# A change to a kernel

A Trainium2 kernel in raw Bass. Each change is traced through the code before it is run; then its result is given, and at the end why.

## The inputs

From the reference program:

~~~python
D_MODEL = 1024
BATCH = 1
SEQ = 1024
DEPTH = 2
DEC_BATCH = 1
DEC_SEQ = 64
PAST_LEN = 512
CHUNK = 64
WIDTH_A = 512
WIDTH_B = 512
MIX_WIDTH = WIDTH_A + WIDTH_B
SSM_GROUP_CH = 16
SSM_GROUPS = WIDTH_A // SSM_GROUP_CH
SSM_STATE = 64
POOL_WINDOWS = (2, 4, 8, 16)
POOL_GROUPS = len(POOL_WINDOWS)
POOL_GROUP_CH = WIDTH_B // POOL_GROUPS
POOL_HIST = max(POOL_WINDOWS) - 1
D_FF = 4 * D_MODEL
RMS_EPS = 1e-5
DT_MIN = 1e-3
DT_MAX = 1e-1
kernel_name = "s5_pool_hybrid_stream_step"
_drawn_inputs = setup_inputs
def setup_inputs(seed: int = 0) -> dict:
    key = jax.random.key(seed)
    ks = jax.random.split(key, 24)
    f32 = jnp.float32
    nrm = lambda k, s, sc: jax.random.normal(k, s, f32) * sc
    n_idx = jnp.arange(SSM_STATE, dtype=f32)
    lam_re = -0.5 + 0.01 * jax.random.normal(ks[5], (DEPTH, SSM_GROUPS, SSM_STATE), f32)
    lam_im = math.pi * n_idx[None, None, :] + 0.01 * jax.random.normal(ks[6], (DEPTH, SSM_GROUPS, SSM_STATE), f32)
    log_dt = jax.random.uniform(ks[7], (DEPTH, SSM_GROUPS), f32, math.log(DT_MIN), math.log(DT_MAX))
    return {
        "x_prompt": nrm(ks[0], (BATCH, SEQ, D_MODEL), 1.0),
        "x_sample": nrm(ks[1], (DEC_BATCH, DEC_SEQ, D_MODEL), 1.0),
        "state_ssm_re": nrm(ks[2], (DEPTH, DEC_BATCH, SSM_GROUPS, SSM_STATE), 0.1),
        "state_ssm_im": nrm(ks[3], (DEPTH, DEC_BATCH, SSM_GROUPS, SSM_STATE), 0.1),
        "state_pool": nrm(ks[4], (DEPTH, DEC_BATCH, POOL_HIST, WIDTH_B), 1.0),
        "g_mix": 1.0 + nrm(ks[8], (DEPTH, D_MODEL), 0.02),
        "g_ffn": 1.0 + nrm(ks[9], (DEPTH, D_MODEL), 0.02),
        "w_in": nrm(ks[10], (DEPTH, D_MODEL, MIX_WIDTH), D_MODEL ** -0.5),
        "ssm_lambda_re": lam_re,
        "ssm_lambda_im": lam_im,
        "ssm_log_dt": log_dt,
        "ssm_b_re": nrm(ks[11], (DEPTH, SSM_GROUPS, SSM_STATE, SSM_GROUP_CH), (2 * SSM_GROUP_CH) ** -0.5),
        "ssm_b_im": nrm(ks[12], (DEPTH, SSM_GROUPS, SSM_STATE, SSM_GROUP_CH), (2 * SSM_GROUP_CH) ** -0.5),
        "ssm_c_re": nrm(ks[13], (DEPTH, SSM_GROUPS, SSM_GROUP_CH, SSM_STATE), (2 * SSM_STATE) ** -0.5),
        "ssm_c_im": nrm(ks[14], (DEPTH, SSM_GROUPS, SSM_GROUP_CH, SSM_STATE), (2 * SSM_STATE) ** -0.5),
        "ssm_d": nrm(ks[15], (DEPTH, WIDTH_A), 1.0),
        "w_glu": nrm(ks[16], (DEPTH, WIDTH_A, WIDTH_A), WIDTH_A ** -0.5),
        "w_pool": nrm(ks[17], (DEPTH, POOL_GROUPS, POOL_GROUP_CH, POOL_GROUP_CH), POOL_GROUP_CH ** -0.5),
        "pool_scale": 1.0 + nrm(ks[18], (DEPTH, WIDTH_B), 0.05),
        "w_out": nrm(ks[19], (DEPTH, MIX_WIDTH, D_MODEL), MIX_WIDTH ** -0.5),
        "w_ff1": nrm(ks[20], (DEPTH, D_MODEL, D_FF), D_MODEL ** -0.5),
        "w_ff2": nrm(ks[21], (DEPTH, D_FF, D_MODEL), D_FF ** -0.5),
        "g_final": 1.0 + nrm(ks[22], (D_MODEL,), 0.02),
    }
def setup_inputs(seed=0):
    import zlib
    import numpy as np
    out = dict(_drawn_inputs(seed))
    spreads = {}
    factors = {'ssm_lambda_re': 3.14, 'ssm_c_re': 3.127, 'ssm_c_im': 3.169, 'g_final': 2.815}
    for name, (base, spread) in spreads.items():
        noise = np.random.default_rng([zlib.crc32(name.encode()), seed]).standard_normal(out[name].shape)
        drawn = base * np.exp(spread * noise) if base else spread * noise
        out[name] = __import__('jax').numpy.asarray(drawn.astype(out[name].dtype))
    for name, factor in factors.items():
        out[name] = (out[name] * factor).astype(out[name].dtype)
    return out
~~~

## The kernel

This version passes the check below. Parts that the changes do not touch are left out, as marked.

~~~python
from contextlib import ExitStack
import numpy as np
import concourse.bass as bass
from concourse import mybir
F32 = mybir.dt.float32
F32R = mybir.dt.float32r
ALU = mybir.AluOpType
ACT = mybir.ActivationFunctionType
P = 128
DM = 1024
LAYERS = 2
SEQ, DSEQ = 1024, 64
BLK = 8
JP, JS = SEQ // BLK, DSEQ // BLK
J = JP + JS
JW = J + 1
T = BLK * J
TB = -(-T // 128)
KD = DM // P
KA = 4
DFF = 4 * DM
GROUPS, CH, ST = 32, 16, 64
GP = GROUPS // 2
EPS = 1e-5
CHUNKS = ((0, 3), (3, 6), (6, 8))
WIDE = 3 * J
B_WIN, B_WOB, B_GLU, B_WOA, B_FF = 0, 8, 12, 14, 18
FFC = DFF // P // KD
NC = 2 * FFC
# ... lines 30 to 36 stand in the diff
    starts, ends, at = [], [], 0
    for l in range(LAYERS):
        at += before
        sizes = [seven if cc in SEVEN[l] else usual for cc in range(NC)]
        starts.append([at + sum(sizes[:cc]) for cc in range(NC)])
        at += sum(sizes)
        ends.append(at)
    return starts, ends
FF_BLOCK, BLOCK_ENDS = chunk_starts(B_FF, 2 * KA, KA)
FF_TILE, TILE_ENDS = chunk_starts(T_FF, KA + KD, KA)
FF_USUAL, USUAL_ENDS = chunk_starts(0, 1, 0)
FF_SEVEN, SEVEN_ENDS = chunk_starts(0, 0, 1)
LAYER_BLOCK, BLOCKS = (0, BLOCK_ENDS[0]), BLOCK_ENDS[-1]
LAYER_TILE = (0, TILE_ENDS[0])
N_HIDDEN = KA * USUAL_ENDS[-1]
NM = 17
C_LRE, C_LIM, C_LDT = 0, 16, 32
C_M = 48
C_BRE = C_M + NM * GP
C_BIM, C_CRE, C_CIM = C_BRE + 256, C_BRE + 512, C_BRE + 768
C_ID = C_BRE + 1024
C_HIST = C_ID + 128
C_RC = C_HIST + 64
NPP = C_RC + 64
L_FFN, L_NEXT, L_SCALE, NLP = 0, 8, 16, 20
D_D, D_INIT, ND = 0, 32, 64
TWO_PI = 6.283185307179586
C1 = 6.28125
C2 = 0.00193500518798828125
C3 = TWO_PI - C1 - C2
MAGIC = 12582912.0
KERNEL_AFTER = {3: 0, 4: 1, 6: 2, 7: 3}
def small_numbers():
    order = []
    def sums(phase):
        order.extend(("sum", phase, c) for c in range(3))
    def turns(l, q):
        order.extend(("turn", l, q, ri) for ri in range(2))
    def kernels(l, q):
        order.extend(("kernel", l, q, gl) for gl in range(2))
    def drives(l, q):
        order.extend(("drive", l, 4 * q + g) for g in range(4))
# ... lines 79 to 82 left out
    for t in range(2, 8):
        if 3 <= t < 7:
            drives(0, t - 3)
        if t < 6:
            turns(0, t - 2)
        if t in KERNEL_AFTER:
            kernels(0, KERNEL_AFTER[t])
# ... lines 90 to 96 left out
    for q in range(4):
        turns(1, q)
        kernels(1, q)
# ... lines 100 to 108 left out
def hybrid_trunk(nc, x_in, w_blocks, w_pool, prep_in, gain0, layer_in, dstate_in,
                 y_out, pool_out, ssm_out):
    x_hist = nc.dram_tensor("x_kept", (KD, P, T), F32, kind="Internal").ap()
    ua_dram = nc.dram_tensor("ua_dram", (KA * P, BLK, J), F32, kind="Internal").ap()
    ya_dram = nc.dram_tensor("ya_dram", (KA, P, 8, J), F32, kind="Internal").ap()
    bt_dram = nc.dram_tensor("bt_dram", (P, GP, 2, P), F32, kind="Internal").ap()
    rot_dram = nc.dram_tensor("rot_dram", (P, 4 * GP // 2 * J), F32, kind="Internal").ap()
    cy_dram = nc.dram_tensor("cy_dram", (LAYERS, P, GP, 2, P), F32, kind="Internal").ap()
    k_dram = nc.dram_tensor("k_dram", (LAYERS, CH, GROUPS, 240), F32, kind="Internal").ap()
    SM = small_numbers()
    with ExitStack() as ctx:
# ... lines 120 to 143 left out
        cy = at("carry_weights", 2 * H, [P, GP, 2, P])
# ... lines 145 to 158 left out
        bt_all = at("drive_weights", E + 4352, [P, GP, 2, P])
# ... lines 160 to 165 left out
        class Prep:
            def __init__(self, l):
# ... lines 168 to 199 left out
                self.mag, self.th, self.k, self.r, self.s = (
                    at(f"prep_{n}_{l}", z + 272 * i, [P, NM, GP])
                    for i, n in enumerate(("mag", "phase", "turns", "reduced", "sine")))
# ... lines 203 to 335 left out
        def w_parts(b):
            if b >= BLOCKS - 2:
                return whi_last[:, b % 2, :], wlo_last[:, b % 2, :]
            turns = sum(FF_BLOCK[l][cc] + KA <= b for l in range(LAYERS) for cc in SEVEN[l])
            return whi[:, (b + turns) % 2, :], wlo[:, (b + turns) % 2, :]
        def ring(w_part, g):
            return w_part[:, g % 4 // 2, 512 * (g % 2):512 * (g % 2) + 512]
        def part_of_raw(i):
            return raw[:, i // 2, 512 * (i % 2):512 * (i % 2) + 512]
        def group_source(q, i):
            return (part_of_raw(0), part_of_raw(1), part_of_raw(2), part_of_raw(3),
                    extra[:, 0, :], extra[:, 2, :], extra[:, 1 + 2 * q, :])[i]
        def operand_at(i):
            src, h = ((tr, 0), (tr, 0), (tr, 0), (ts, 1), (tr, 1), (ts, 0), (tr, 0))[i]
            return src[:, h * HALF:(h + 1) * HALF]
        def banks(n):
            first = (0, 6, 2, 4)[n % 4]
            return acc[:, first:first + 2, 0:PART]
        def in_parts(flat):
            return flat.rearrange("p (h n) -> p h n", h=2)
        def group_drained(eng, g):
            eng.wait_ge(group_hi, g + 1)
            eng.wait_ge(group_lo[g % 4], 16 * (g // 4 + 1))
        def prepared(eng):
            eng.wait_ge(rot_out, 16)
            eng.wait_ge(bt_out, 64)
            eng.wait_ge(cy_out, 256)
            eng.wait_ge(k_out, 512)
        def last_tile(i):
            c, m = divmod(i, KD)
            a, b = CHUNKS[c]
            return c, m, slice(a * J, b * J), ps[i % 6 // 3][:, i % 3, 0:(b - a) * J]
        def folded(slot, half):
            return slot.rearrange("p (n k m) -> p k n m", n=2, k=KA)[:, 2 * half:2 * half + 2]
# ... lines 370 to 376 stand in the diff
            r = prep_of[l].rot if nh == 2 else prep_of[l].rot[:, h:h + 1]
            t0, t1 = (tmp[:, i, 0:nh * 8 * n].rearrange("p (h g j) -> p h g j", h=nh, j=n) for i in range(2))
            fr, fi = (r[:, :, i, :, n - 1:n].broadcast_to([P, nh, 8, n]) for i in range(2))
            sr, si = (r[:, :, i, :, 0:n] for i in range(2))
            for ri, (a, b, op) in enumerate(((sr, si, ALU.subtract), (si, sr, ALU.add))):
                step.wait()
                tt(t0, a, fr, ALU.mult)
                tt(t1, b, fi, ALU.mult)
                step.wait()
                tt(r[:, :, ri, :, n:2 * n], t0, t1, op)
        def first_rotations(step, copy, tt, l, sizes, tmp):
            d = prep_of[l]
            step.wait()
            for i in range(2):
                copy(d.rot[:, :, i, :, 0:1], d.phase[:, i, :].rearrange("p (h g) -> p h g", h=2).unsqueeze(3))
            for n in sizes:
                doubled(step, tt, l, n, slice(0, 2), tmp)
        block = ctx.enter_context(nc.Block())
        @block.sync
        def _(sp):
            def fetch(b):
                l = int(b >= LAYER_BLOCK[1])
                n = b - LAYER_BLOCK[l]
                if b > 1:
                    sp.wait_ge(wlo_made, b - 1)
                if n < B_FF:
                    sp.dma_start(raw[:, b % 2, :], w_blocks[l * NB + n]).then_inc(raw_landed[b % 2], 16)
                    return
                cc = max(c for c in range(NC) if FF_BLOCK[l][c] <= b)
                n = b - FF_BLOCK[l][cc]
                o = l * NB + B_FF + 16 * (cc // 2)
                if n < KA:
                    if n < 2 and cc - 1 in SEVEN[l]:
                        z = FF_SEVEN[l][cc - 1]
# ... lines 411 to 477 left out
            for l in range(LAYERS):
# ... lines 479 to 499 left out
                for b in range(LB + B_FF + 2, BLOCK_ENDS[l] + 2):
                    if b < BLOCKS:
                        fetch(b)
                    for cc in SEVEN[l]:
# ... lines 504 to 526 left out
        def _(pe):
# ... lines 528 to 571 left out
            def turns(l, q):
                d = prep_of[l]
                pe.wait_ge(x_quart, l * 4 + q + 1)
                for ri in range(2):
                    out = small_at(SM["turn", l, q, ri])
                    for g in range(4):
                        mm = pe.transpose(out[:, g * P:(g + 1) * P],
                                          d.xq[:, ri, g, :, :].rearrange("p t c -> p (t c)"),
                                          d.pp[:, C_ID:C_ID + P])
                    mm.then_inc(small_done, 1)
            def kernels(l, q):
                d = prep_of[l]
                pe.wait_ge(y_quart, l * 4 + q + 1)
                outs = [small_at(SM["kernel", l, q, gl]) for gl in range(2)]
                for ri, b in enumerate((d.bbr, d.bbi)):
                    for g in range(4):
                        for gl in range(2):
                            rows = slice(ST * gl, ST * gl + ST)
                            mm = pe.matmul(outs[gl][32 * g:32 * g + CH, 0:P], b[rows, 4 * q + g, :],
                                           d.yq[rows, ri, g, 0:BLK, :].rearrange("p t c -> p (t c)"),
                                           start=(ri == 0), stop=(ri == 1))
                            if g == 3 and ri == 1:
                                mm.then_inc(small_done, 1)
            def drives(l, q):
                pe.wait_ge(ublk_in[q], 16 * BLK * (l + 1))
                if l == 0:
                    pe.wait_ge(small_free, SM["turn", 0, q, 1] + 1 + 2)
                elif q == 0:
                    pe.wait_ge(bt_in, 16)
                for g in range(4):
                    n = SM["drive", l, 4 * q + g]
# ... lines 603 to 610 left out
            def seven_products(l, cc):
                z = FF_SEVEN[l][cc]
                for n in range(N_READ):
# ... lines 614 to 619 left out
                    elif n == 1:
                        pe.wait_ge(small_free, SM[(("kernel", 1, 3, 1), ("sum", 3, 2))[l]] + 1 + 2)
# ... lines 622 to 636 left out
            for l in range(LAYERS):
# ... lines 638 to 672 left out
                for t in range(0 if l else 2, KD):
# ... lines 674 to 687 left out
                    if l == 0:
                        if 3 <= t < 7:
                            drives(0, t - 3)
                        if 2 <= t < 6:
                            turns(0, t - 2)
                        if t in KERNEL_AFTER:
                            kernels(0, KERNEL_AFTER[t])
                        if t == 5:
                            mixes()
                    elif 2 <= t < 6:
# ... lines 698 to 721 left out
                def carry(q):
# ... lines 723 to 741 left out
                if l == 0:
# ... lines 743 to 747 left out
                    carry(0)
# ... lines 749 to 752 left out
                    carry(1)
                    wob(6)
                    carry(2)
                    carry(3)
                    wob(7)
                else:
                    first_wobs()
                    first_wobs_end()
                    carry(0)
                    pe.wait_ge(carry_free, GP + 4)
                    fold(2)
                    wob(2)
                    carry(1)
                    wob(3)
                    pe.wait_ge(carry_free, GP + 8)
                    fold(3)
                    wob(4)
                    carry(2)
                    wob(5)
                    carry(3)
                    wob(6)
                    wob(7)
                block_at(LB + B_GLU)
                for n in range(2):
                    tile_at(LT + T_GLU + n)
                    for k in range(KA - 1):
                        if n == 0:
                            pe.wait_ge(zlo_made, l * KA + k + 1)
                        products(n, LB + B_GLU, KA * n + k, k, zhi, zlo, k == 0, False)
                pe.wait_ge(zlo_made, l * KA + KA)
                for n in range(2):
                    products(n, LB + B_GLU, KA * n + KA - 1, KA - 1, zhi, zlo, False, True).then_inc(tile_done, 1)
                for n in range(2, KA):
                    half_tile(B_GLU, T_GLU, n, zhi, zlo)
                block_at(LB + B_WOA)
                for n in range(2):
                    tile_at(LT + T_WOA + n)
                    for k in range(KA - 1):
                        if n == 0:
                            pe.wait_ge(ya_made, l * KA + k + 1)
                        products(n, LB + B_WOA, KA * n + k, k, yah, yal, k == 0, False)
                pe.wait_ge(ya_made, l * KA + KA)
                for n in range(2):
# ... lines 796 to 801 stand in the diff
                        def ready(k):
                            if cc == 0 and m == 0:
                                pe.wait_ge(h_made, l * 16 + 8 + k + 1)
                            if cc == 0 and m == 1 and k == 2:
                                sum_part(2 * l + 1, 2)
                        n = ff1_tile(l, cc, m)
                        tile_at(n)
                        if m < 2 and cc - 1 in SEVEN[l]:
                            pe.wait_ge(seven_read, N_READ * FF_SEVEN[l][cc] - 1 + m)
                        block_at(ff_block(l, cc, m))
                        product(n % 2, ff_block(l, cc, m), 0, KD, hhi, hlo, ready)
# ... lines 813 to 820 stand in the diff
                    if l == LAYERS - 1 and cc == NC - 1:
                        break
                    n = ff2_tile(l, cc, 0)
                    block_at(ff_block(l, cc, KA))
                    for m in range(2):
                        tile_at(n + m)
                        for k in range(KA - 1):
                            if m == 0:
                                pe.wait_ge(hid_made, KA * FF_USUAL[l][cc] + k + 1)
                            products((n + m) % 2, ff_block(l, cc, KA), KA * m + k, k, ghi, glo, k == 0, False)
                    pe.wait_ge(hid_made, KA * FF_USUAL[l][cc] + KA)
                    for m in range(2):
                        products((n + m) % 2, ff_block(l, cc, KA), KA * m + KA - 1, KA - 1, ghi, glo, False, True).then_inc(tile_done, 1)
                    for m in range(2, KD):
                        if m % 2 == 0:
# ... lines 836 to 848 stand in the diff
                pe.wait_ge(sq_added, 21 + 7 * (c + 1))
                pe.matmul(out[:, 0:(b - a) * J], ones[:, :], rms[:, a * J:b * J],
                          start=True, stop=True).then_inc(small_done, 1)
            def last_products(i, ks):
                _, m, cols, out = last_tile(i)
                wh, wl = w_parts(ff_block(1, NC - 1, KA + m // 2))
                for k in ks:
                    lhs = slice((KA * (m % 2) + k) * P, (KA * (m % 2) + k + 1) * P)
                    for n, (wt, xt) in enumerate(((wh, ghi), (wh, glo), (wl, ghi))):
                        mm = pe.matmul(out, wt[:, lhs], xt[:, k, cols],
                                       start=(k == 0 and n == 0), stop=(k == KA - 1 and n == 2))
                return mm
            tile_at(ff2_tile(1, NC - 1, 0))
            for i in range(4):
                if i % 2 == 0:
                    block_at(ff_block(1, NC - 1, KA + i // 2))
                if i == 3:
                    tile_at(ff2_tile(1, NC - 1, 1))
                for k in range(KA - 1):
                    if i == 0:
                        pe.wait_ge(hid_made, N_HIDDEN - KA + k + 1)
                    last_products(i, (k,))
            pe.wait_ge(hid_made, N_HIDDEN)
            for i in range(4):
                last_products(i, (KA - 1,)).then_inc(last_done, 1)
            for i in range(4, 3 * KD):
                if i >= 6:
                    pe.wait_ge(last_free, i - 5)
                if i < KD and i % 2 == 0:
                    block_at(ff_block(1, NC - 1, KA + i // 2))
                last_products(i, range(KA)).then_inc(last_done, 1)
                if i >= KD and i % KD == 1:
                    last_sum(i // KD - 1)
            last_sum(2)
        @block.scalar
        def _(act):
# ... lines 885 to 934 left out
            def turns(l, q):
                d = prep_of[l]
                if l == 0 and q:
                    act.wait_ge(small_done, SM["drive", 0, 4 * q - 1] + 1)
                if l:
                    if q == 0:
                        act.wait_ge(rot_out, 16)
                    else:
                        act.wait_ge(bt_out, 16 * q)
                for ri in range(2):
                    n = SM["turn", l, q, ri]
                    act.wait_ge(small_done, n + 1)
                    act.activation(d.bt[:, :, ri, :], sm[n % 2][:, :].rearrange("p (g n) -> p g n", n=P),
                                   ACT.Copy).then_inc(small_free, 1)
            def kernels(l, q):
                d = prep_of[l]
                if l * 4 + q:
                    act.wait_ge(k_out, 64 * (l * 4 + q))
                if l == 0 and q == 0:
                    act.wait_ge(ua_out, 16 * KA)
                for gl in range(2):
                    n = SM["kernel", l, q, gl]
                    act.wait_ge(small_done, n + 1)
                    act.activation(d.kst[:, gl, :], sm[n % 2][:, 0:P], ACT.Copy).then_inc(small_free, 1)
            def drives(l, q):
                if l == 0 and q == 0:
                    act.wait_ge(first_rot, 1)
                for g in range(4 * q, 4 * q + 4):
                    n = SM["drive", l, g]
# ... lines 964 to 995 left out
                act.activation(d.mag[:, :, :], d.mag[:, :, :], ACT.Exp).then_inc(prep_a, 1)
                act.activation(d.s[:, :, :], d.r[:, :, :], ACT.Sin).then_inc(prep_a, 1)
                act.activation(d.k[:, :, :], d.r[:, :, :], ACT.Sin, scale=0.5).then_inc(prep_a, 1)
            def group_ready(l, cc, n):
                z = FF_SEVEN[l][cc]
                q, i = divmod(n, 7)
                if n < 4:
                    act.wait_ge(tile_done, ff1_tile(l, cc, 2 + n // 2) + 1)
                else:
                    act.wait_ge(seven_done, N_READ * z + 2 * (n - 4) + 2)
                if i in (0, 5, 6):
                    act.wait_ge(quarter_in[(0, 1, 3)[(0, 5, 6).index(i)]], 32 * (2 * z + q + 1))
                else:
                    act.wait_ge(quarter_summed, N_SUM * z + 4 * q + {4: 1, 1: 2, 2: 3, 3: 4}[i])
            def minus_high(l, cc, n):
                group_ready(l, cc, n)
                act.activation(ring(wlo, N_GROUP * FF_SEVEN[l][cc] + n), group_source(*divmod(n, 7)), ACT.Copy,
                               scale=-1.0).then_inc(group_minus, 1)
            def high(l, cc, n):
                act.activation(ring(whi, N_GROUP * FF_SEVEN[l][cc] + n), group_source(*divmod(n, 7)),
                               ACT.Copy).then_inc(group_hi, 1)
            def seven_hidden(l, cc):
                z = FF_SEVEN[l][cc]
                def squares(m):
                    act.wait_ge(tile_free, ff1_tile(l, cc, m) + 1 + 2)
                    for h in (1, 0):
                        part = (tr, ts)[m % 2][:, h * HALF:(h + 1) * HALF]
                        act.activation(part, part, ACT.Square).then_inc(half_squared, 1)
                def operand(j, i):
                    if i in (1, 2, 4, 6):
                        act.wait_ge(operand_summed, N_SUM * z + 4 * j + {1: 1, 2: 2, 4: 3, 6: 4}[i])
                    elif i == 0:
                        act.wait_ge(half_squared, N_SUM * z + 4 * j + 2)
                    else:
                        act.wait_ge(half_squared, N_SUM * z + 4 * j + 4)
# ... lines 1031 to 1036 stand in the diff
                    operand(j, 1)
                    if j:
                        for n in range(2):
                            minus_high(l, cc, n)
                            high(l, cc, n)
                        minus_high(l, cc, 2)
                        high(l, cc, 2)
                    squares(2 * j + 1)
                    if j == 0:
                        ahead(ff_block(l, cc, 3), ff1_tile(l, cc, 1))
                        for i in range(2, 7):
                            operand(j, i)
                minus_high(l, cc, 3)
                operand(1, 2)
                minus_high(l, cc, 4)
                operand(1, 3)
                high(l, cc, 3)
                operand(1, 4)
                high(l, cc, 4)
                operand(1, 5)
                operand(1, 6)
                for n in range(5, N_GROUP):
                    minus_high(l, cc, n)
                    high(l, cc, n)
                for n in range(2):
                    act.wait_ge(seven_done, N_READ * z + 24 + 4 * n)
                    split_hi(ff_block(l, cc + 1, n))
            for m in range(KD):
                act.dma_start(x[:, m, :], x_in[m]).then_inc(x_in_s[m], 16)
            act.wait_ge(const_in, 16)
            def first_high(m):
                act.wait_ge(x_in_s[m], 16)
                act.activation(hhi[:, m, :], x[:, m, :], ACT.Copy, scale=g0[:, m:m + 1]).then_inc(hhi_made, 1)
            def first_square(m):
                if m > 2:
# ... lines 1072 to 1092 left out
            for l in range(LAYERS):
# ... lines 1094 to 1100 left out
                for t in range(KD):
# ... lines 1102 to 1114 left out
                    if l == 0:
                        if 3 <= t < 7:
                            drives(0, t - 3)
                        if 2 <= t < 6:
                            turns(0, t - 2)
                        if t in KERNEL_AFTER:
                            kernels(0, KERNEL_AFTER[t])
# ... lines 1122 to 1173 left out
                    gelus(0)
                    carried(2)
                    gelus(1)
                    carried(3)
                else:
                    decays(1, 3)
                    carried(0)
                    wob_ahead(0)
                    carried(1)
                    wob_ahead(1)
                    gelus(0)
                    carried(2)
                    gelus(1)
                    wob_ahead(2)
                    carried(3)
                act.wait_ge(st_v, l * 4 + 4)
                z(0)
                gelus(2)
                z(1)
                z(2)
                gelus(3)
                z(3)
                wob_ahead(3)
                for m in range(KA):
                    act.wait_ge(tile_done, LT + T_GLU + m + 1)
                    for pt_, out in halves(ps[m % 2], (tr, ts)[m % 2][:, :]):
                        ins = act.activation(out, pt_, ACT.Sigmoid)
                    ins.then_inc(tile_free, 1)
                    if m % 2:
                        ahead(LB + B_GLU + m // 2 + 2, LT + T_GLU + m)
                    act.wait_ge(glu_made, l * KA + m + 1)
                    act.activation(yah[:, m, :], ya[:, m, :], ACT.Copy).then_inc(yah_made, 1)
                for m in range(KD):
                    act.wait_ge(tile_free, LT + T_WOA + m + 1 + 2)
# ... lines 1208 to 1213 stand in the diff
                        seven_hidden(l, cc)
                        continue
                    for m in range(KA):
                        n = ff1_tile(l, cc, m)
                        ends = l == LAYERS - 1 and cc == NC - 1 and m == KA - 1
                        if ends:
                            ahead(ff_block(l, cc, m) + 2, n)
                        act.wait_ge(tile_free, n + 1 + 2)
                        act.activation(ghi[:, m, :], tr[:, :], ACT.Square).then_inc(ghi_made, 1)
                        if not ends:
                            ahead(ff_block(l, cc, m) + 2, n)
                        if l == 0:
                            if cc == 0 and m == 1:
# ... lines 1227 to 1234 stand in the diff
                        n = ff2_tile(l, cc, m)
                        if cc == NC - 1:
                            act.wait_ge(tile_free, n + 1 + 2)
# ... lines 1238 to 1250 stand in the diff
                act.wait_ge(small_done, n + 1)
                act.activation(rms[:, a * J:b * J], sm[n % 2][:, 0:(b - a) * J], ACT.Sqrt,
                               scale=1.0 / DM, bias=eps_col[:, :]).then_inc(small_free, 1)
            for j in range(2):
                ahead(ff_block(1, NC - 1, KA + 2 + j), ff1_tile(1, NC - 1, KA - 1))
            for i in range(3 * KD):
                c, m, cols, _ = last_tile(i)
                act.wait_ge(last_free, i + 1)
                if m > 2:
                    act.wait_ge(sq_added, 21 + 7 * c + m - 2)
                act.activation(((tr, ts)[m % 2] if m else rms)[:, cols], x[:, m, cols], ACT.Square).then_inc(sq_made, 1)
                if c and m == 1:
                    last_roots(c - 1)
            last_roots(2)
            act.wait_ge(y_out_s, 16 * KD)
            act.wait_ge(hist_out_s, 16 * LAYERS)
            act.wait_ge(fin_out, 16 * LAYERS)
        @block.vector
        def _(v):
            step = Steps(v, dve)
            v.sem_inc(tile_free, 2)
            def tt(out, a, b, op):
                step(v.tensor_tensor(out, a, b, op))
            def copy(out, a):
                step(v.tensor_copy(out, a))
            def ttw(out, a, b, op):
                step.wait()
                tt(out, a, b, op)
            def split_lo(b):
                if b < BLOCKS:
                    v.wait_ge(whi_made, b + 1)
                    hi, lo = w_parts(b)
                    v.tensor_tensor(lo, raw[:, b % 2, :], f32(hi), ALU.subtract).then_inc(wlo_made, 1)
            def low_h(m, n, gain):
# ... lines 1285 to 1464 left out
            def rotations(l, piece, tmp=None):
# ... lines 1466 to 1469 left out
                elif piece == 1:
# ... lines 1471 to 1484 left out
            def drive_weights(l, q):
                d = prep_of[l]
                if q:
                    v.wait_ge(small_done, SM["turn", l, q - 1, 1] + 1)
                if l and q == 0:
                    v.wait_ge(rot_out, 16)
                pr, pi = (t[:, 0:BLK, 4 * q:4 * q + 4].rearrange("p m g -> p g m").unsqueeze(3)
                          .broadcast_to([P, 4, BLK, CH]) for t in (d.pwr, d.pwi))
                br, bi = (t[:, 4 * q:4 * q + 4, :].unsqueeze(2).broadcast_to([P, 4, BLK, CH]) for t in (d.bbr, d.bbi))
                t0, t1 = (d.pt[:, i, 0:512].rearrange("p (g m c) -> p g m c", m=BLK, c=CH) for i in range(2))
                step.wait()
                tt(t0, pr, br, ALU.mult)
                tt(t1, pi, bi, ALU.mult)
                step.wait()
                tt(d.xq[:, 0, :, :, :], t0, t1, ALU.subtract)
                step.wait()
                tt(t0, pr, bi, ALU.mult)
                tt(t1, pi, br, ALU.mult)
                step.wait()
                v.tensor_tensor(d.xq[:, 1, :, :, :], t0, t1, ALU.add).then_inc(x_quart, 1)
                v.wait_ge(x_quart, l * 4 + q + 1)
            def carry_weights(l, q):
                d = prep_of[l]
                if q:
                    v.wait_ge(small_done, SM["kernel", l, q - 1, 1] + 1)
                    v.wait_ge(cy_out, 32 * (l * 4 + q))
                cr = d.pp[:, C_CRE:C_CRE + 256].rearrange("p (g c) -> p g c", c=CH)
                ci = d.pp[:, C_CIM:C_CIM + 256].rearrange("p (g c) -> p g c", c=CH)
                pr, pi = (t[:, BLK:2 * BLK + 1, 4 * q:4 * q + 4].rearrange("p m g -> p g m").unsqueeze(3)
                          .broadcast_to([P, 4, BLK + 1, CH]) for t in (d.pwr, d.pwi))
                t0, t1 = (d.pt[:, i, :].rearrange("p (g m c) -> p g m c", m=BLK + 1, c=CH) for i in range(2))
                ab = [[t[:, 4 * q:4 * q + 4, :].unsqueeze(2).broadcast_to([P, 4, BLK + 1, CH]) for t in pair]
                      for pair in ((cr, ci), (d.nci, cr))]
                step.wait()
                tt(t0, pr, ab[0][0], ALU.mult)
                tt(t1, pi, ab[0][1], ALU.mult)
                step.wait()
                tt(d.yq[:, 0, :, :, :], t0, t1, ALU.subtract)
                step.wait()
                tt(t0, pr, ab[1][0], ALU.mult)
                tt(t1, pi, ab[1][1], ALU.mult)
                step.wait()
                v.tensor_tensor(d.yq[:, 1, :, :, :], t0, t1, ALU.subtract).then_inc(y_quart, 1)
                v.wait_ge(y_quart, l * 4 + q + 1)
# ... lines 1529 to 1562 left out
            def pre(l, q, tmp=scratch):
                v.wait_ge(small_free, SM["drive", l, 4 * q + 3] + 1 + 2)
# ... lines 1565 to 1613 left out
            for l in range(LAYERS):
# ... lines 1615 to 1628 left out
                def win_b(t):
                    k = KD - 1 - t
                    v.wait_ge(tile_done, LT + t + 1)
                    if l == 0 and t == KD - 1:
                        v.wait_ge(small_done, SM["turn", 0, 3, 1] + 1)
# ... lines 1634 to 1670 left out
                if l == 0:
                    drive_weights(0, 0)
# ... lines 1673 to 1676 left out
                    carry_weights(0, 0)
                    drive_weights(0, 1)
# ... lines 1679 to 1682 left out
                    drive_weights(0, 2)
                    split_lo(5)
                    carry_weights(0, 1)
# ... lines 1686 to 1688 left out
                    drive_weights(0, 3)
# ... lines 1690 to 1692 left out
                    carry_weights(0, 2)
# ... lines 1694 to 1696 left out
                    carry_weights(0, 3)
# ... lines 1698 to 1751 left out
                    pooled_low(2)
                    pooled(1, 0)
                    pooled_low(3)
                    split_lo(LB + 9)
                    post(1, 2)
                    wob(0)
                    wob(1)
                    pre(1, 3, late)
                    split_lo(LB + 10)
                    scan(1, 3)
                    wob(2)
                    post(1, 3)
                    wob(3)
                    wob(4)
                    split_lo(LB + 11)
                    wob(5)
                    wob(6)
                for q in range(KA):
                    v.wait_ge(z_made, l * KA + q + 1)
                    v.tensor_tensor(zlo[:, q, :], ya[:, q, :], f32(zhi[:, q, :]), ALU.subtract).then_inc(zlo_made, 1)
                wob(KD - 1)
                split_lo(LB + B_WOB + 3 + 2)
                for m in range(KA):
                    v.wait_ge(tile_free, LT + T_GLU + m + 1 + 2)
                    v.tensor_tensor(ya[:, m, :], ya[:, m, :], (tr, ts)[m % 2][:, :], ALU.mult).then_inc(glu_made, 1)
                    if m % 2:
                        split_lo(LB + B_GLU + m // 2 + 2)
                    v.wait_ge(yah_made, l * KA + m + 1)
                    v.tensor_tensor(yal[:, m, :], ya[:, m, :], f32(yah[:, m, :]), ALU.subtract).then_inc(ya_made, 1)
                for m in range(KD):
                    add_to_x(LT + T_WOA + m, m)
                    if m:
                        low_h(m - 1, l * 16 + 8 + m - 1, lp[:, L_FFN:L_FFN + KD])
                    if m % 2 and m < KD - 1:
# ... lines 1786 to 1791 stand in the diff
                        seven_chunk(l, cc)
                        continue
                    for m in range(KA):
                        n = ff1_tile(l, cc, m)
                        v.wait_ge(tile_done, n + 1)
                        for pt_, out, r in halves(ps[n % 2], tr[:, :], (rms[:, :],)):
                            ins = v.scalar_tensor_tensor(out, pt_, 0.0, r, ALU.max, ALU.mult)
                        ins.then_inc(tile_free, 1)
                        v.wait_ge(tile_free, n + 1 + 2)
                        ends = l == LAYERS - 1 and cc == NC - 1 and m == KA - 1
                        if ends:
                            split_lo(ff_block(l, cc, m) + 2)
                        v.tensor_tensor(ts[:, :], tr[:, :], tr[:, :], ALU.mult).then_inc(sq_v, 1)
                        if not ends:
                            split_lo(ff_block(l, cc, m) + 2)
                        h = KA * FF_USUAL[l][cc] + m + 1
                        v.wait_ge(sq_v, h)
                        v.wait_ge(ghi_made, h)
                        v.tensor_tensor(glo[:, m, :], ts[:, :], f32(ghi[:, m, :]), ALU.subtract).then_inc(hid_made, 1)
                        if l == 0:
                            if cc == 0 and m == 1:
# ... lines 1813 to 1823 stand in the diff
                    for m in range(KD):
                        n = ff2_tile(l, cc, m)
                        add_to_x(n, m)
                        if turning and m:
                            low_h(m - 1, l * 16 + 16 + m - 1, lp[:, L_NEXT:L_NEXT + KD])
                        if turning and m == KD - 1:
                            low_h(m, l * 16 + 16 + m, lp[:, L_NEXT:L_NEXT + KD])
                        if m % 2:
# ... lines 1832 to 1842 stand in the diff
                v.reciprocal(rms[:, a * J:b * J], rms[:, a * J:b * J]).then_inc(rstd, 1)
                v.wait_ge(rstd, 12 + c + 1)
            def outputs(c, first, last):
                a, b = CHUNKS[c]
                for m in range(first, last):
                    v.scalar_tensor_tensor(x[:, m, a * J:b * J], x[:, m, a * J:b * J], lp[:, L_NEXT + m:L_NEXT + m + 1],
                                           rms[:, a * J:b * J], ALU.mult, ALU.mult).then_inc(y_made, 1)
            for j in range(2):
                split_lo(ff_block(1, NC - 1, KA + 2 + j))
            def last_square(m):
                a, b = CHUNKS[2]
                v.wait_ge(sq_made, 32 + 2 * KD + m + 1)
                if m > 1:
                    v.wait_ge(sq_added, 21 + 7 * 2 + m - 1)
                v.tensor_tensor(rms[:, a * J:b * J], rms[:, a * J:b * J], (tr, ts)[m % 2][:, a * J:b * J],
                                ALU.add).then_inc(sq_added, 1)
            for i in range(3 * KD):
                c, m, cols, out = last_tile(i)
                v.wait_ge(last_done, i + 1)
                v.tensor_tensor(x[:, m, cols], out, x[:, m, cols], ALU.add).then_inc(last_free, 1)
                if c == 2 and m > 1:
                    last_square(m - 1)
                if c and m == 1:
                    last_inverse(c - 1)
                if c and m > 2:
                    ends = (0, 1, 3, 5, 6, 8)
                    outputs(c - 1, ends[m - 3], ends[m - 2] if c == 1 or m < KD - 1 else ends[m - 2] - 1)
            last_square(KD - 1)
            outputs(1, KD - 1, KD)
            last_inverse(2)
            outputs(2, 0, KD)
        @block.gpsimd
        def _(pool):
            def add_squares(phase):
                for m in range(1, KD):
# ... lines 1878 to 1889 left out
            def fix_kernel(l, q):
# ... lines 1891 to 1904 left out
                pool.wait_ge(small_free, SM["kernel", l, q, 1] + 1 + 2)
# ... lines 1906 to 1911 left out
            def drive_weights_out(q):
                pool.wait_ge(small_free, SM["turn", 1, q, 1] + 1 + 2)
# ... lines 1914 to 2015 left out
def kernel(**inputs):
# ... lines 2017 to 2065 left out
    args = [nc.dram_tensor(n, v.shape, F32, kind="ExternalInput").ap() for n, v in arrays.items()]
    outs = {"y_t": (KD, P, T), "pool_t": (LAYERS, P, 128), "ssm_t": (LAYERS, P, 64)}
    args += [nc.dram_tensor(n, s, F32, kind="ExternalOutput").ap() for n, s in outs.items()]
# ... lines 2069 to 2078 left out
~~~

## The check

Each version is built for the chip and then run in the instruction-level simulator with its race detector on. The run must end, and the outputs must be finite and agree with the reference within bounds. A version can fail by a data race, a semaphore race, a deadlock, NaN or inf, wrong values, a read of memory that it has not written, or a refusal by the build. The simulator fills memory that was never written with NaN and refuses most reads of bytes that still belong to an earlier tile.

## Change 1, to the kernel above

~~~diff
--- before.py
+++ after.py
@@ -30,7 +30,7 @@
 NB = B_FF + 2 * KD * FFC
 HALF = T // 2
 PART = HALF // 2
-SEVEN = (tuple(range(3, 7)), tuple(range(7)))
+SEVEN = (tuple(range(2, 7)), tuple(range(7)))
 N_READ, N_GROUP, N_SUM = 28, 14, 8
 T_WIN, T_WOB, T_GLU, T_WOA, T_FF = 0, 8, 16, 20, 28
 def chunk_starts(before, usual, seven):
@@ -370,7 +370,10 @@
         def no_gaps(k):
             for f, g in ((slice(0, JP), slice(2, JP + 2)), (slice(JP, J), slice(JP + 4, J + 4))):
                 yield (lambda flat: flat[:, k, :].rearrange("p (t j) -> p t j", j=J)[:, :, f]), ub[:, KA - 1 - k, :, g]
-        PREP_CHUNKS = {1: 0, 2: 2}
+        FF1_TABLES = {0: ("drive", 0), 1: ("carry", 0), 2: ("drive", 1), 3: ("carry", 1)}
+        FF2_TABLES = {1: ("drive", 2), 3: ("carry", 2), 5: ("drive", 3), 6: ("carry", 3)}
+        FF1_TURNED = {1: ("turn", 0), 2: ("kernel", 0), 3: ("turn", 1)}
+        FF2_TURNED = {1: ("kernel", 1), 3: ("turn", 2), 5: ("kernel", 2), 7: ("turn", 3)}
         ROTATION_TILES = {0: 0, 2: 1, 4: 2, 6: 3}
         def doubled(step, tt, l, n, h, tmp):
             nh = 2 if h == slice(0, 2) else 1
@@ -796,6 +799,8 @@
                     products(n, LB + B_WOA, KA * n + KA - 1, KA - 1, yah, yal, False, True).then_inc(tile_done, 1)
                 for n in range(2, KD):
                     half_tile(B_WOA, T_WOA, n, yah, yal)
+                def tables(kind, q):
+                    (turns if kind == "turn" else kernels)(1, q)
                 pe.wait_ge(carry_free, l * GP + GP)
                 for cc in range(NC):
                     for m in range(KA):
@@ -813,8 +818,10 @@
                         if cc == 0 and m == 0:
                             sum_part(2 * l + 1, 0)
                             sum_part(2 * l + 1, 1)
-                        if l == 0 and m == 2 and cc in PREP_CHUNKS:
-                            turns(1, PREP_CHUNKS[cc])
+                        if l == 0 and cc == 1 and m in FF1_TURNED:
+                            tables(*FF1_TURNED[m])
+                        if l == 0 and cc == 2 and m == 0:
+                            kernels(1, 3)
                     if cc in SEVEN[l]:
                         seven_products(l, cc)
                         continue
@@ -836,13 +843,8 @@
                             block_at(ff_block(l, cc, KA + m // 2))
                         tile_at(n + m)
                         product((n + m) % 2, ff_block(l, cc, KA + m // 2), KA * (m % 2), KA, ghi, glo)
-                        if l == 0 and cc in PREP_CHUNKS:
-                            if m == 3:
-                                kernels(1, PREP_CHUNKS[cc])
-                            elif m == 5:
-                                turns(1, PREP_CHUNKS[cc] + 1)
-                            elif m == 7:
-                                kernels(1, PREP_CHUNKS[cc] + 1)
+                        if l == 0 and cc == 1 and m in FF2_TURNED:
+                            tables(*FF2_TURNED[m])
             def last_sum(c):
                 a, b = CHUNKS[c]
                 out = small_at(SM["sum", 4, c])
@@ -1031,6 +1033,8 @@
                     act.activation(seven_hi[:, i, j, :], operand_at(i), ACT.Copy).then_inc(operand_hi, 1)
                 for j in range(2):
                     squares(2 * j)
+                    if z == 0 and j == 0:
+                        kernels(1, 3)
                     operand(j, 0)
                     if j == 0:
                         ahead(ff_block(l, cc, 2), ff1_tile(l, cc, 0))
@@ -1208,6 +1212,8 @@
                     finish(m, 2 * l + 1, lp[:, L_FFN:L_FFN + KD], None)
                     if m % 2:
                         ahead(LB + B_WOA + m // 2 + 2, LT + T_WOA + m)
+                def tables(kind, q):
+                    (turns if kind == "turn" else kernels)(1, q)
                 roots(2 * l + 1)
                 for cc in range(NC):
                     if cc in SEVEN[l]:
@@ -1227,8 +1233,8 @@
                                 exponents(1)
                             if cc == 0 and m == 2:
                                 sines(1)
-                            if m == 2 and cc in PREP_CHUNKS:
-                                turns(1, PREP_CHUNKS[cc])
+                            if cc == 1 and m in FF1_TURNED:
+                                tables(*FF1_TURNED[m])
                     if l == LAYERS - 1 and cc == NC - 1:
                         break
                     for m in range(KD):
@@ -1238,13 +1244,8 @@
                             finish(m, 2 * l + 2, lp[:, L_NEXT:L_NEXT + KD], x_hist[m])
                         if m % 2:
                             ahead(ff_block(l, cc, KA + m // 2) + 2, n)
-                        if l == 0 and cc in PREP_CHUNKS:
-                            if m == 3:
-                                kernels(1, PREP_CHUNKS[cc])
-                            elif m == 5:
-                                turns(1, PREP_CHUNKS[cc] + 1)
-                            elif m == 7:
-                                kernels(1, PREP_CHUNKS[cc] + 1)
+                        if l == 0 and cc == 1 and m in FF2_TURNED:
+                            tables(*FF2_TURNED[m])
             def last_roots(c):
                 a, b = CHUNKS[c]
                 n = SM["sum", 4, c]
@@ -1786,6 +1787,8 @@
                         split_lo(LB + B_WOA + m // 2 + 2)
                 low_h(KD - 1, l * 16 + 8 + KD - 1, lp[:, L_FFN:L_FFN + KD])
                 split_lo(LB + B_WOA + KD // 2 - 1 + 2)
+                def tables(kind, q):
+                    (drive_weights if kind == "drive" else carry_weights)(1, q)
                 inverse(2 * l + 1)
                 for cc in range(NC):
                     if cc in SEVEN[l]:
@@ -1813,11 +1816,8 @@
                                 angles(1)
                             elif cc == 0 and m == 2:
                                 discretised(1)
-                            elif cc in PREP_CHUNKS:
-                                if m == 1:
-                                    drive_weights(1, PREP_CHUNKS[cc])
-                                if m == 2:
-                                    carry_weights(1, PREP_CHUNKS[cc])
+                            elif cc == 1:
+                                tables(*FF1_TABLES[m])
                     if l == LAYERS - 1 and cc == NC - 1:
                         break
                     turning = cc == NC - 1 and l + 1 < LAYERS
@@ -1832,11 +1832,8 @@
                             split_lo(ff_block(l, cc, KA + m // 2) + 2)
                         if l == 0 and cc == 0 and m in ROTATION_TILES:
                             rotations(1, ROTATION_TILES[m])
-                        if l == 0 and cc in PREP_CHUNKS:
-                            if m == 3:
-                                drive_weights(1, PREP_CHUNKS[cc] + 1)
-                            elif m == 5:
-                                carry_weights(1, PREP_CHUNKS[cc] + 1)
+                        if l == 0 and cc == 1 and m in FF2_TABLES:
+                            tables(*FF2_TABLES[m])
             def last_inverse(c):
                 a, b = CHUNKS[c]
                 v.wait_ge(small_free, SM["sum", 4, c] + 1 + 2)
~~~

### Trace

1. Hunks in diff order.
   - `SEVEN[0]` becomes 2..6. This changes `FF_BLOCK`, `FF_TILE`, `FF_USUAL`, `FF_SEVEN` and the `w_parts` slots.
   - `PREP_CHUNKS` gives way to four schedule tables.
   - PE: `tables` is defined. turns/kernels of layer 1 move into chunk 1 (`sm` banks, `small_done`), with `kernels(1,3)` after tile 0 of chunk 2.
   - ACT `seven_hidden`: `kernels(1,3)` after `squares(0)` when z is 0 (`d.kst`, `small_free`).
   - ACT chunk loop: the copies move to chunk 1.
   - DVE chunk loop: all eight weight builds move to chunk 1 (`xq`, `yq`, `pt`, `x_quart`, `y_quart`).

2. Does the order of small PSUM tiles still match `small_numbers`? For layer 1 it lists turn q, then kernel q, for q = 0..3. PE in chunk 1 runs FF1 m=1 turn 0, m=2 kernel 0, m=3 turn 1. FF2 runs m=1 kernel 1, m=3 turn 2, m=5 kernel 2, m=7 turn 3. Chunk 2, m=0 runs kernel 3. ACT has the same seven in chunk 1 from the same tables, then kernel 3 inside chunk 2. The counts of `small_done` and `small_free` rise in number order on each engine.

3. Do the counters derived from `SEVEN` stay consistent? For layer 0, `FF_USUAL` counts 0, 1, then 2 through the seven chunks, and chunk 7 starts at 2. `hid_made` waits use `KA * FF_USUAL` on PE, and DVE forms `h` from it too. `N_HIDDEN` falls by 4. Chunk 2 has z=0, chunk 3 has z=1, and layer 1 starts at z=5. The `seven_read` wait is skipped at chunk 2 because chunk 1 is usual; at chunk 3 it asks 28*1-1+m, that is 27 and 28.

4. The seven-chunk count before layer 1 changes from 4 to 5, so slot parity flips there. Does the weight ring still meet `w_parts`? A seven chunk z starts `ring` at group 14z, slot (14z % 4)//2 = z % 2. Its four FF1 blocks start at an even b with `turns` = z, so slot z % 2. Its 14 groups cover 7 slots and end on slot z % 2; the next block has turns z+1 and takes the other slot. At z=0: groups 0..13 end on slot 0, and the next block uses slot 1. At z=5: slot 1 first, slot 0 after. The last two blocks use `whi_last` by b % 2. Tile sizes 4 and 12 and block sizes 4 and 8 are all even, so `ps` and `raw` parity is unchanged. Any left-out line of layer 1 naming a fixed slot cannot be checked.

5. DVE against PE in chunk 1, FF1. DVE m=0 runs `drive_weights(1,0)`: it waits `rot_out` 16 and raises `x_quart` to 5. The last rotation piece is issued at FF2 m=6 of chunk 0, before. DVE m=1 runs `carry_weights(1,0)`, waiting `cy_out` only for q > 0. PE after m=1 runs turn 0, needing `x_quart` 5. DVE m=2 runs drive 1, waiting for turn 0's `small_done`; PE issues turn 0 after product m=1, which precedes product m=2. DVE m=3 runs carry 1, waiting for kernel 0, issued after product m=2, and `cy_out` 160. PE after m=3 runs turn 1 with `x_quart` 6 from DVE m=2. `hid_made` and `split_lo` both stand before the tables in each DVE trip, so PE's next operands do not wait on the tables.

6. FF2 of chunk 1. DVE m=1 drive 2 waits turn 1 (PE, end of FF1). PE m=1 kernel 1 needs `y_quart` 6 from DVE FF1 m=3. DVE m=3 carry 2 waits kernel 1. PE m=3 turn 2 needs `x_quart` 7 from DVE m=1. DVE m=5 drive 3 waits turn 2. PE m=5 kernel 2 needs `y_quart` 7 from DVE m=3. DVE m=6 carry 3 waits kernel 2, issued after product 5 and before product 6. PE m=7 turn 3 needs `x_quart` 8 from DVE m=5. Every wait points at an earlier place; no cycle on these two engines.

7. Reuse of the preparation buffers: `xq` is rewritten only after the preceding turn's `small_done`, `yq` after the preceding kernel's `small_done` and `cy_out`. `d.bt` waits `bt_out` 16*q and `d.kst` waits `k_out` 64*(4+q). `pt` is reused by DVE behind `step.wait()`. These waits travel inside the functions, so compressing the schedule into one chunk drops none of them.

8. `kernels(1,3)` straddles chunk 2. PE issues it after product m=0 with `y_quart` 8 already promised by DVE FF2 m=6 of chunk 1. It needs `small_free` from the turn 3 copies, at FF2 m=7 on ACT. ACT reaches its copy after `squares(0)`, which waits `tile_free` of tile 0; the printed waits let DVE produce that from `tile_done` of tile 0, which PE signals before kernel 3. No loop there. The copy's `k_out` 448 wait rests on quarter 2's output, whose issuing lines are left out.

9. Does the small bank get overwritten by the seven products? `banks(1)` takes acc banks 6 and 7, and PE at `n == 1` waits `small_free` for kernel (1,3,1) plus 1 plus 2. ACT frees it before its first `operand`, so the wait is met and it still protects banks used by the late kernel.

10. Do seven-chunk buffers share bytes with the layer 1 preparation still being shipped out? `prepared` waits `k_out` 512, meaning kernel 3 of layer 1 has landed, but its callers are left out. The printed `seven_hidden` has no `prepared(act)`, so ACT cannot block itself ahead of the copy. In the old order kernel 3 also came just before the first seven chunk, so a caller holding the first extra loads would still hold them. If a caller on SP or DVE stood ahead of tile 0 of the first seven chunk, ACT's copy would never come; no printed line places one there. This stays open on unseen lines.

11. `group_ready` for z=0 waits tile 2 or 3 of FF1 and `quarter_in` 32; both lie after kernel 3 on ACT, while PE tiles 1..3 need splits from ACT `ahead` after `operand(0,0)`. That operand waits only `half_squared` 2, raised by ACT's own `squares(0)`. Progress continues. Removed blocks on all three engines carried no wait outside the moved functions.

12. Forecast: numbering, quarter order, ring parity and counters all agree in the printed lines. The riskiest new access is PE's late kernel in the small banks during a seven chunk, closed by `pe.wait_ge(small_free, SM[(("kernel", 1, 3, 1), ...)[l]] + 1 + 2)`. The remaining doubt is a hang or a race at the unseen `prepared` callers. A pass is the more likely result.

Verdict before the run: it passes the check (chance of passing: 63 in 100).

### Result

The version deadlocked.

~~~text
DeadlockException: Deadlock detected!
simulate(): machine quiescent with 25 timeline(s) still parked — deadlock:
  core 0 I-15872: parked on SemWait { wait: SyncWait { sync_type: semaphore, id: 106, ant_name: Some("small_done"), wait_mode: sem_ge_imm, wait_value: Some(55), wait_reg: None }, receive_overhead_ns: 8 }
  core 0 I-18628: parked on SemWait { wait: SyncWait { sync_type: semaphore, id: 102, ant_name: Some("whi_made"), wait_mode: sem_ge_imm, wait_value: Some(34), wait_reg: None }, receive_overhead_ns: 7 }
  core 0 I-21457: parked on SemWait { wait: SyncWait { sync_type: semaphore, id: 107, ant_name: Some("small_free"), wait_mode: sem_ge_imm, wait_value: Some(58), wait_reg: None }, receive_overhead_ns: 35 }
  core 0 I-281: parked on SemWait { wait: SyncWait { sync_type: semaphore, id: 103, ant_name: Some("wlo_made"), wait_mode: sem_ge_imm, wait_value: Some(34), wait_reg: None }, receive_overhead_ns: 0 }
  core 0 I-3899: parked on SemWait { wait: SyncWait { sync_type: semaphore, id: 107, ant_name: Some("small_free"), wait_mode: sem_ge_imm, wait_value: Some(57), wait_reg: None }, receive_overhead_ns: 29 }
[cut]
~~~

## Trying a fix

The message, cut after five waits, stops DVE at `whi_made` 34: `split_lo(33)`, chunk 1, FF2 m=3. That split needs the ACT `ahead` of m=3, behind `kernels(1, 1)` at m=1. ACT's likely wait there is `small_done` 55, tile 54. PE has no such m: it multiplies m=0 and 1 in separate loops, and its table test stands inside `for m in range(2, KD)`. So `FF2_TURNED = {1: ("kernel", 1)` is skipped on PE, which likely parks in turn 2, tile 56, at `small_free` 57. The 58 fits Pool's `fix_kernel(1, 1)`; SP's `wlo_made` 34 is `fetch(35)`. Steps 2 and 6 wrongly place PE's kernel 1 at m=1. A repair needs an m both engines visit, before turn 2: 2. The other `FF2_TURNED` keys exceed 1; `FF1_TURNED` fits its loop.

~~~diff
--- before.py
+++ after.py
@@ -374,5 +374,5 @@
         FF2_TABLES = {1: ("drive", 2), 3: ("carry", 2), 5: ("drive", 3), 6: ("carry", 3)}
         FF1_TURNED = {1: ("turn", 0), 2: ("kernel", 0), 3: ("turn", 1)}
-        FF2_TURNED = {1: ("kernel", 1), 3: ("turn", 2), 5: ("kernel", 2), 7: ("turn", 3)}
+        FF2_TURNED = {2: ("kernel", 1), 3: ("turn", 2), 5: ("kernel", 2), 7: ("turn", 3)}
         ROTATION_TILES = {0: 0, 2: 1, 4: 2, 6: 3}
         def doubled(step, tt, l, n, h, tmp):
~~~

PE now issues kernel 1 after product 2, with `y_quart` 6 promised by DVE in FF1 m=3; ACT copies it at m=2, before the `ahead` that DVE's m=3 split needs. DVE's carry 2 at m=3 still finds kernel 1 issued earlier. Tile order stays numerical, and no count or buffer changes. The hidden risk is kernel 3 inside chunk 2, where left-out DVE or SP lines may wait for `k_out` 512 too early; a pass stays more likely. Chance of passing: 77 in 100.

The patched version passed the check.

The run confirms that the unmatched key 1 caused the deadlock, and that no left-out wait for `k_out` 512 blocks kernel 3. The tile numbers 54 and 56 rest on left-out lines; the patched version was not run on a chip. The patch cures the fault: PE issues kernel 1. It gives up only ACT's copy of kernel 1 at m=1, now at m=2; by the printed code, a lookup in PE's second `for m in range(2):` loop would keep key 1, but that was not run.

## Why change 1 failed

The rule comes from the code: an increment whose instruction is never emitted cannot satisfy its wait. Before the change the removed FF2 branches tested m = 3, 5 and 7 on PE and ACT, and 3 and 5 on DVE, which PE's `for m in range(2, KD):` and the full loops of ACT and DVE all reach. On the chip the same unmet wait would be expected to hang the kernel (not run); the Trainium skill's page on debugging hangs names unsatisfiable semaphore waits as a usual cause.

The trace in hindsight. Step 6 went wrong, and step 2 before it. Both list PE as running kernel 1 at FF2 m=1, and step 6 ends "Every wait points at an earlier place; no cycle on these two engines." The m values were read from the table and never run through PE's loop. Matching the keys 1, 3, 5 and 7 against `range(2, KD)` would have dropped key 1, while ACT and DVE print `for m in range(KD):`.

Step 2's claim that counts rise in number order on each engine also fails: PE jumps from turn 1 to turn 2. Step 12 repeats the error where it says that numbering and quarter order agree in the printed lines. It put the remaining doubt at unseen `prepared` callers, while the fault stood in printed lines; the patched version passed with those callers unchanged. Step 11 is also wrong about tile 1, though this plays no part in the deadlock: the block of that tile in chunk 2 is the one that `ahead(ff_block(l, cc, KA + m // 2) + 2, n)` names at FF2 m=7 of chunk 1, so only tiles 2 and 3 need the `ahead` calls in `seven_hidden`.

To carry over. When one schedule table keyed by a loop index is consulted on several engines, check each key against the actual range of the loop holding the lookup on every engine, since an engine that peels its first trips skips those keys unless the peeled code consults the table too, and the partner's wait can then go unmet.
